# A change to a kernel

A Trainium2 kernel in Tile. Each change is traced through the code before it is run; then its result is given, and at the end why.

## The inputs

From the reference program:

~~~python
D_MODEL = 1024
BATCH = 1
SEQ = 1024
DEPTH = 1
CHUNK = 64
Q_BLOCK = 128
A_HEADS = 8
A_HEAD_DIM = 64
A_WIDTH = A_HEADS * A_HEAD_DIM
IDX_HEADS = 4
IDX_DIM = 64
TOPK_MAX = 256
REL_BUCKETS = 32
REL_MAX_DIST = 128
SSM_GROUPS = 16
SSM_GROUP_CH = 16
SSM_WIDTH = SSM_GROUPS * SSM_GROUP_CH
SSM_STATE = 64
DT_MIN = 0.001
DT_MAX = 0.1
MEM_TOKENS = 256
MEM_HEADS = 4
MEM_HEAD_DIM = 64
MEM_WIDTH = MEM_HEADS * MEM_HEAD_DIM
N_BRANCHES = 3
FFN_DIM = 2816
NORM_EPS = 1e-6
IN_SPLITS = (A_WIDTH, A_HEAD_DIM, A_HEAD_DIM, IDX_HEADS * IDX_DIM, IDX_DIM, IDX_HEADS,
             SSM_WIDTH, MEM_WIDTH, N_BRANCHES * D_MODEL)
W_IN_COLS = (A_WIDTH + 2 * A_HEAD_DIM + IDX_HEADS * IDX_DIM + IDX_DIM + IDX_HEADS
             + SSM_WIDTH + MEM_WIDTH + N_BRANCHES * D_MODEL)
kernel_name = 'hybrid_dsa_s5_memory_macaron_block'
~~~

The reference program's inputs, by name, type and shape:

~~~text
x: float32 [1, 1024, 1024]
mem: float32 [1, 256, 1024]
ffn1_norm: float32 [1, 1024]
ffn1_w_in: float32 [1, 1024, 5632]
ffn1_w_out: float32 [1, 2816, 1024]
mix_norm: float32 [1, 1024]
w_in: float32 [1, 1024, 4548]
a_q_gain: float32 [1, 64]
a_k_gain: float32 [1, 64]
rel_bias: float32 [32, 8]
w_o_a: float32 [1, 512, 1024]
ssm_lambda_re: float32 [1, 16, 64]
ssm_lambda_im: float32 [1, 16, 64]
ssm_log_dt: float32 [1, 16]
ssm_b_re: float32 [1, 16, 64, 16]
ssm_b_im: float32 [1, 16, 64, 16]
ssm_c_re: float32 [1, 16, 16, 64]
ssm_c_im: float32 [1, 16, 16, 64]
ssm_d: float32 [1, 256]
w_glu: float32 [1, 256, 2048]
mem_norm: float32 [1, 1024]
w_mem_kv: float32 [1, 1024, 512]
m_q_gain: float32 [1, 64]
m_k_gain: float32 [1, 64]
w_o_m: float32 [1, 256, 1024]
w_out: float32 [1, 1024, 1024]
ffn2_norm: float32 [1, 1024]
ffn2_w_in: float32 [1, 1024, 5632]
ffn2_w_out: float32 [1, 2816, 1024]
final_norm: float32 [1, 1024]
~~~

## The kernel

This version passes the check below. Parts that the changes do not touch are left out, as marked.

~~~python
from contextlib import ExitStack, contextmanager
import concourse.bass as bass
import concourse.tile as tile
from concourse import mybir
from concourse._compat import with_exitstack
F32 = mybir.dt.float32
F16 = mybir.dt.float16
BF = mybir.dt.bfloat16
I32 = mybir.dt.int32
AF = mybir.ActivationFunctionType
OP = mybir.AluOpType
AX = mybir.AxisListType
PSUM = bass.MemoryType.PSUM
DRAM = bass.MemoryType.DRAM
P = 128
S = 1024
D = 1024
ND = D // P
HT = 512
FFN = 2816
NF = FFN // P
EPS = 1e-6
SCALE_C = float(204 << 23)
INV_MUL = 2.0 ** 50
# ... lines 25 to 41 left out
def sp(ap):
    return ap.rearrange("p (a t) -> p a t", a=2)
class Engine:
    def __init__(self, model, name, engine):
        self.model, self.name, self.engine = model, name, engine
# ... lines 47 to 57 left out
    def __init__(self, nc):
        self.nc = nc
        self.t = {n: 0.0 for n in self.ENGINES}
        self.dma, self.end = 0.0, 0.0
        self.wrote, self.used, self.last, self.slots, self.ring, self.free = {}, {}, {}, {}, {}, set()
        for n in self.ENGINES:
            setattr(self, n, Engine(self, n, getattr(nc, n)))
    def tile(self, t, bufs):
        ring = self.slots.setdefault(t.tensor.slot_key(), [])
        ring.append(t.tensor.name)
        if len(ring) > bufs:
            self.ring[t.tensor.name] = self.last.get(ring[-bufs - 1], 0.0)
        return t
# ... lines 71 to 97 left out
        at = max([self.t[e]] + [self.ring.get(a.tensor.name, 0.0) for a in outs])
# ... lines 99 to 124 left out
    def __init__(self, model):
        self.model = model
        self.threads, self.ev, self.fired, self.stream = [], {}, [], None
# ... lines 128 to 130 left out
    def add(self, gen, prio):
        self.threads.append([prio, self.t, None, gen])
# ... lines 133 to 143 left out
        m.end = self.t
# ... lines 145 to 174 left out
class Seg:
    def __init__(self, parts, nk, cols, rows=None, mul=1.0, base=None, k0=0):
        self.parts, self.nk, self.cols, self.rows, self.mul, self.base, self.k0 = parts, nk, cols, rows, mul, base, k0
        self.n = nk * cols
    def ready(self, t):
        return self.rows is None or self.rows.n >= self.k0 + self.nk and t >= self.rows.at[self.k0 + self.nk - 1]
    def cuts(self):
        n, m = (self.n, S) if self.rows is None else (self.nk, max(1, S // 2 // self.cols))
        return [(c, min(n, c + m)) for c in range(0, n, m)]
    def of_rows(self, a):
# ... lines 185 to 191 stand in the diff
        for g in segs:
            self.steps += [(self.square, g, c0, c1) for c0, c1 in g.cuts()]
        self.mark["square"] = self.first = len(self.steps)
        for i, g in enumerate(segs):
            if g.rows is not None:
                self.steps.append((self.weigh, g))
            self.steps.append((self.scale, g))
            self.mark["scale", i] = len(self.steps)
            self.steps += [(self.split, g, c0, c1) for c0, c1 in g.cuts()]
            self.mark["split", i] = len(self.steps)
        self.last = len(self.steps)
    def load(self, _):
        kb, nc = self.kb, self.kb.nc
        self.f = nc.tile(kb.wst.tile([P, self.n], F32, name="wf", tag="wf"), 2)
        o = 0
        for g in self.segs:
            g.f = self.f[:, o:o + g.n]
            g.w = g.f.rearrange("p (k c) -> p k c", k=g.nk)
            g.o = o
            o += g.n
            for c0, src in g.parts:
                nc.sync.dma_start(g.w[:, :, c0:c0 + src.shape[1]], src.rearrange("(k p) c -> p k c", p=P))
    def square(self, g, c0, c1):
        kb, nc = self.kb, self.kb.nc
        if c0 == 0:
            g.ss = kb.small.tile([P, 3], F32, name="wss", tag="wss", bufs=8)
            g.nss = len(g.cuts()) if g.rows is None else 1
            if g.rows is not None:
                g.rq = kb.small.tile([P, g.nk], F32, name="wrq", tag="wrq", bufs=6)
        if g.rows is None:
            nc.scalar.activation(kb.junk(c1 - c0), g.f[:, c0:c1], AF.Square, accum_out=g.ss[:, c0 // S:c0 // S + 1])
            return
        for k in range(c0, c1):
            acc = g.rq[:, k:k + 1]
            if k % 2 and g.cols <= 256:
                nc.vector.scalar_tensor_tensor(kb.junk2(g.cols), g.w[:, k], 1.0, g.w[:, k], op0=OP.mult, op1=OP.mult,
                                               accum_out=acc)
            else:
                nc.scalar.activation(kb.junk(g.cols), g.w[:, k], AF.Square, accum_out=acc)
    def weigh(self, g):
        kb, nc = self.kb, self.kb.nc
        j = kb.small.tile([P, g.nk], F32, name="wj", tag="wj", bufs=2)
        nc.vector.scalar_tensor_tensor(j, g.rq, 1.0, g.of_rows(g.rows.inv2), op0=OP.mult, op1=OP.mult,
                                       accum_out=g.ss[:, 0:1])
    def scale(self, g):
        kb, nc = self.kb, self.kb.nc
        t = kb.small.tile([P, 3], F32, name="wsc", tag="wsc", bufs=12)
        kb.cross_pow2(g.ss, g.nss, t)
        g.s, g.inv = t[:, 1:2], t[:, 2:3]
        if g.base is None:
            nc.vector.tensor_scalar(g.inv, t[:, 0:1], INV_MUL * g.mul, None, op0=OP.mult)
        else:
            nc.vector.tensor_scalar(g.inv, t[:, 0:1], INV_MUL * g.mul, g.base, op0=OP.mult, op1=OP.mult)
        if g.rows is not None:
            g.sc = kb.small.tile([P, g.nk], F32, name="wrs", tag="wrs", bufs=6)
            nc.vector.tensor_scalar(g.sc, g.of_rows(g.rows.inv), g.s, None, op0=OP.mult)
        self.inv = self.segs[0].inv
# ... lines 249 to 255 stand in the diff
        g.hl = hl.rearrange("p (j k c) -> p j k c", j=2, k=g.nk)
        if g.rows is None:
            nc.scalar.activation(h[:, c0:c1], g.f[:, c0:c1], AF.Copy, scale=g.s)
            nc.vector.scalar_tensor_tensor(l[:, c0:c1], g.f[:, c0:c1], g.s, h[:, c0:c1], op0=OP.mult, op1=OP.subtract)
        else:
            for k in range(c0, c1):
                nc.scalar.activation(g.hl[:, 0, k], g.w[:, k], AF.Copy, scale=g.sc[:, k:k + 1])
# ... lines 263 to 268 stand in the diff
                and (f != self.scale or t >= self.kb.due("ms")))
    def behind(self, m):
        v = m.t["vector"]
        return v if self.steps[self.stage][0] in (self.weigh, self.scale) else max(m.t["scalar"], v)
    def go(self, mark=None):
        upto = self.last if mark is None else self.mark[mark]
        while self.stage < upto:
            self.step()
    def step(self):
        m = self.kb.nc
        f, *a = self.steps[self.stage]
        end, m.end = m.end, 0.0
# ... lines 281 to 290 stand in the diff
            self.blocks.append(b)
    def begin(self, w, segs=None):
        i = self.pos[id(w)]
        if i > self.seen + 1:
            yield f"block{i - 1}"
        if i > self.seen:
# ... lines 297 to 306 stand in the diff
        for j in range(max(self.seen, 0), min(self.seen + 4, len(self.blocks))):
            b = self.blocks[j]
            if b.stage == 0:
# ... lines 310 to 341 stand in the diff
        nc.vector.scalar_tensor_tensor(hl[:, 1], src, t[:, 2:3], hl[:, 0], op0=OP.mult, op1=OP.subtract)
        self.n, self.at[k] = k + 1, nc.t["vector"] + 0.12
    def x(self, half):
        return lambda i, k: self.t[k][:, i, half * HT:(half + 1) * HT]
class Builder:
    def __init__(self, ctx, tc):
        self.ctx, self.tc, self.nc = ctx, tc, Model(tc.nc)
        en = ctx.enter_context
        self.const = en(tc.tile_pool(name="const", bufs=1))
        self.small = en(tc.tile_pool(name="small", bufs=2))
        self.wst = en(tc.tile_pool(name="wst", bufs=2))
        self.whl = en(tc.tile_pool(name="whl", bufs=3))
        self.tmp = en(tc.tile_pool(name="tmp", bufs=2))
        self.ps, self.rings = None, {}
# ... lines 356 to 361 stand in the diff
        self.ones_b = self.const.tile([P, P], BF, name="ones_b")
        nc.vector.memset(self.ones_b, 1.0)
        io = self.t2("io").bitcast(I32)[:, 0:P]
        nc.gpsimd.iota(io, pattern=[[1, P]], base=0, channel_multiplier=-1)
        self.ident = self.const.tile([P, P], F32, name="ident")
# ... lines 367 to 369 left out
        self.ident_h = self.const.tile([P, P], F16, name="ident_h")
        nc.vector.tensor_copy(self.ident_h, self.ident)
        nc.scalar.activation(self.junk(1), self.ones[:, 0:1], AF.Square)
    def junk(self, n):
        return self.small.tile([P, S], F16, name="junk", tag="junk", bufs=1)[:, 0:n]
    def junk2(self, n):
        return self.small.tile([P, 256], F16, name="junk2", tag="junk2", bufs=1)[:, 0:n]
    @contextmanager
    def psum(self, name, mm, ms, lg=0, ao=0):
        with self.tc.tile_pool(name=name, bufs=1, space=PSUM) as self.ps:
            self.n_ps = {"mm": mm, "ms": ms, "lg": lg, "ao": ao}
            yield self.ps
    def bank(self, tag, dt=F32):
        n = self.n_ps[tag]
        t = self.nc.tile(self.ps.tile([P, 2048 // mybir.dt.size(dt)], dt, name=tag, tag=tag, bufs=n), n)
        self.rings[tag] = t.tensor.slot_key()
        return t
    def due(self, tag):
        ring, n = self.nc.slots.get(self.rings.get(tag), []), self.n_ps[tag]
        return self.nc.last.get(ring[-n], 0.0) if len(ring) >= n else 0.0
    def mm(self):
        return self.bank("mm")
    def ms(self):
        return self.bank("ms")
    def t2(self, name):
        return self.nc.tile(self.tmp.tile([P, HT], F32, name=name, tag="t2", bufs=4), 4)
# ... lines 396 to 406 left out
        for _ in range(3):
# ... lines 408 to 432 left out
    def mul(self, o, a, b):
# ... lines 434 to 442 left out
    def load_gains(self, gains):
        nc = self.nc
        n = len(gains)
        rows = self.small.tile([n * ND, P], F32, name="grow", bufs=1)
        for i, g in enumerate(gains):
            nc.scalar.dma_start(rows[i * ND:(i + 1) * ND], g.rearrange("o (k p) -> (o k) p", p=P))
        yield None
        pt = self.ms()
        nc.tensor.transpose(pt[:, 0:n * ND], rows, self.ident[:n * ND, :n * ND])
        self.gcol = self.const.tile([P, n, ND], F32, name="gcol")
# ... lines 453 to 459 stand in the diff
        a = self.small.tile([P, n], F32, name="gsa", bufs=1)
        s = self.small.tile([P, n], F32, name="gsb", bufs=1)
        self.pow2(pt[:, 0:n], a, s)
        nc.vector.tensor_scalar(self.ginv, a, INV_MUL, None, op0=OP.mult)
        self.gs = self.const.tile([P, n, ND], F32, name="gs")
        for i in range(n):
            nc.vector.tensor_scalar(self.gs[:, i], self.gcol[:, i], s[:, i:i + 1], None, op0=OP.mult)
# ... lines 467 to 484 left out
    def load_x(self, xs, xd, xt, v, gains, norm):
        nc = self.nc
        first = self.stream.blocks[0]
# ... lines 488 to 500 left out
            turn(0, k, ("lg", "mm", "ms")[k % 3], act if k % 2 else nc.vector.tensor_copy)
# ... lines 502 to 518 left out
            turn(1, k, "ms", act if k % 3 == 2 else nc.vector.tensor_copy)
# ... lines 520 to 522 left out
    def rstd_row(self, v, n_out):
        nc = self.nc
        n = HT // P
        t = self.small.tile([P, n], F32, name="nv", tag="nv", bufs=2)
        y = self.small.tile([P, n], F32, name="ny", tag="ny", bufs=2)
        nc.vector.tensor_scalar(t, v, 1.0 / D, EPS, op0=OP.mult, op1=OP.add)
        self.rsqrt(y, t, "n")
        yield "dep"
        pr = self.bank("lg")
        for i in range(n):
            nc.tensor.transpose(pr[:, i * P:(i + 1) * P], y[:, i:i + 1].to_broadcast([P, P]), self.ident)
        n_out.append(pr)
        yield "dep"
    def row_sums(self, ss):
        pt = self.ms()
        n = HT // P
        for i in range(n):
            self.nc.tensor.matmul(pt[:, i:i + 1], ss[:, i * P:(i + 1) * P], self.ones[:, 0:1], start=True, stop=True)
        return pt[:, 0:n]
    def norm_split(self, xa, half, sums, gi, name, xs=None):
# ... lines 543 to 548 left out
        hs = {}
        for k in range(ND + 1):
            if k < ND:
                hs[k] = self.t2("hs")
                nc.vector.scalar_tensor_tensor(sp(hs[k]), xa[:, k, :, half] if xs is None else sp(xs[k]), self.gs[:, gi, k:k + 1], sp(r),
                                               op0=OP.mult, op1=OP.mult)
            if k:
                o = hv[:, k - 1, :, half * HT:(half + 1) * HT]
                nc.scalar.activation(o[:, 0], hs[k - 1], AF.Copy)
                (nc.vector if k % 2 else nc.gpsimd).tensor_tensor(o[:, 1], hs.pop(k - 1), o[:, 0], op=OP.subtract)
                if k == 2:
                    soon = nc.end
# ... lines 561 to 566 stand in the diff
            nc.scalar.activation(sp(ss), x, AF.Square)
        else:
            sq = self.t2("sq")
            nc.scalar.activation(sp(sq), x, AF.Square)
            nc.vector.tensor_tensor(ss, ss, sq, op=OP.add)
    def matmul3(self, out, w, x, nk, swap=False, ks=None):
        nc = self.nc
        for k in range(nk) if ks is None else ks:
            for i, (a, b) in enumerate(((0, 0), (1, 0), (0, 1)) if swap else ((0, 0), (0, 1), (1, 0))):
                nc.tensor.matmul(out, w(a, k), x(b, k), start=k == 0 and i == 0, stop=k == nk - 1 and i == 2)
# ... lines 577 to 579 left out
        return o + [(i, h) for i in range(2, n) for h in range(2)]
    @staticmethod
    def tail_order(n, m):
        o = [(i, h) for i in range(n - m) for h in range(2)]
        return o + [(i, h) for h in range(2) for i in range(n - m, n)]
    def ffn_blocks(self, w_in, w_out, gi, rows):
# ... lines 586 to 596 stand in the diff
        gt = {}
        for i, (f, half) in enumerate(self.head_order(NF)):
            if i in (0, 2):
                yield f"h{name}.{half}"
            w = a[f]
            yield from self.stream.begin(w)
            g, u = self.mm(), self.bank("lg")
            for j, out in ((0, g), (1, u)):
                for k0 in range(0, ND, 4):
# ... lines 606 to 612 left out
            rows.more()
            if half == 0:
                gt[f] = pool.tile([P, 2, HT], F32, name="gt", tag="gt", bufs=2)
            si = self.t2("si")
            nc.scalar.activation(si, g, AF.Silu, scale=w.inv)
            nc.vector.scalar_tensor_tensor(gt[f][:, half], u, w.inv, si, op0=OP.mult, op1=OP.mult)
            if half == 1:
# ... lines 620 to 625 stand in the diff
        order = [(d, half, slice(0, HT)) for d, half in self.tail_order(ND, m)]
        d, half, _ = order.pop()
        order += [(d, half, slice(c0, c1)) for c0, c1 in zip(cut, cut[1:])]
        def x_in(i):
            if i < len(order) and order[i][:2] not in xo:
                t = xo[order[i][:2]] = new_xo()
                nc.scalar.dma_start(t, xd_in[order[i][:2]])
        def begun(d, half, s):
            w = blocks[d // per]
            c = (d % per) * P
            yield from self.stream.begin(w, 1)
            acc, x, t = self.mm()[:, s], rows.x(half), xo[d, half][:, s]
# ... lines 638 to 644 stand in the diff
                yield None
            nc.vector.scalar_tensor_tensor(t, acc, g.inv, t, op0=OP.mult, op1=OP.add)
        def ended(n, more):
            d, half, s = order[n]
            w = blocks[d // per]
            c = (d % per) * P
            rows.flush()
            yield from self.stream.begin(w)
            end, x, t = self.bank("lg")[:, s], rows.x(half), xo[d, half][:, s]
            g1 = w.segs[1]
# ... lines 655 to 668 left out
    def keep_x(self, name, xa, ss, xd_out):
        nc = self.nc
        def done(d, half, _, acc, w, xo):
# ... lines 672 to 699 left out
        up = pool.tile([P, 8, 256], F32, name="rup")
        nc.sync.dma_start(up, bass.AP(tensor=br.tensor, offset=br.offset, ap=[[1, P], [384, 8], [1, 256]]))
# ... lines 702 to 710 left out
    def cross_pow2(self, ss, n, t):
        nc = self.nc
        pt = self.ms()
        top = ss.bitcast(BF).rearrange("p (n h) -> p n h", h=2)[:, :, 1]
        for i in range(n):
            nc.tensor.matmul(pt[:, 0:1], self.ones_b, top[:, i:i + 1], start=i == 0, stop=i == n - 1)
        self.pow2(pt[:, 0:1], t[:, 0:1], t[:, 1:2])
    def key_parts(self, pool, k, n, out, scale=None):
# ... lines 719 to 742 left out
        wt = [pool.tile([P, ND, 256], F32, name="mw"), t.rearrange("p i d -> p (i d)").rearrange("p (k c) -> p k c", k=ND)]
        nc.gpsimd.dma_start(wt[0], w[:, 0:256].rearrange("(k p) c -> p k c", p=P))
        ss = self.small.tile([P, 2], F32, name="mss", bufs=1)
# ... lines 746 to 802 left out
        rows, ldt, d_t = tile_("rows", [16, P]), tile_("ldt", [8, 2]), tile_("d", [16, 16])
# ... lines 804 to 824 left out
        rows, ldt, bs, cs_in, d_t = self.s5_in
# ... lines 826 to 863 left out
        nc.scalar.activation(cth, th, AF.Sin, scale=0.5)
# ... lines 865 to 877 left out
        den, a1, f0, f1, u = s8("den"), s8("a1"), s8("f0"), s8("f1"), s8("u")
# ... lines 879 to 941 left out
        u2 = s8("u2")
# ... lines 943 to 1006 left out
    def tok_unit(self, w, n, tok, step=4):
# ... lines 1008 to 1011 left out
        for k0 in range(0, ND, step):
# ... lines 1013 to 1022 left out
        for k0 in range(0, ND, 2):
# ... lines 1024 to 1031 left out
        for half in range(2):
# ... lines 1033 to 1065 left out
        sc = self.small.tile([P, 3], F32, name="ksc", bufs=1)
# ... lines 1067 to 1109 left out
        thr, low, d, u, acc = tile_("thr", I32), tile_("low", I32), tile_("d", I32), tile_("u"), tile_("acc")
# ... lines 1111 to 1296 left out
        for half in range(2):
# ... lines 1298 to 1316 left out
        for half in range(2):
# ... lines 1318 to 1348 left out
        for k0 in range(0, len(cols), 4):
# ... lines 1350 to 1362 left out
        on = self.t2("on")[:, 0:nh * 64].rearrange("p (h d) -> p h d", h=nh)
# ... lines 1364 to 1382 left out
        st = {}
# ... lines 1384 to 1418 left out
        def out(t):
            self.out_turn(st.pop(t), qT[:, t])
# ... lines 1421 to 1430 left out
        st, zs, done, todo = {}, {}, [], []
# ... lines 1432 to 1506 left out
        def out(i):
            if "oh" in st:
                b, oh = st.pop("oh")
                self.out_turn(oh, qT[:, b])
# ... lines 1511 to 1514 left out
    def in_turn(self, n, logits, exps, turn, mix, out, need=None):
        t = self.nc.t
        end, turned, mixed = {}, {}, {}
# ... lines 1518 to 1538 left out
    def mixer_blocks(self, w_in, w_glu, w_o_a, w_o_m, w_out, gi):
        base = self.ginv[:, gi:gi + 1]
# ... lines 1541 to 1545 left out
        w["go"] = [WBlock(self, [Seg([(0, w_glu[:, 256 * i:256 * (i + 1)]), (256, w_glu[:, D + 256 * i:D + 256 * (i + 1)])],
                                     2, HT, w["y"], mul=0.25),
                                 Seg([(0, w_o_m[:, 256 * i:256 * (i + 1)])], 2, 256, base=self.mvs[:, 2:3]),
                                 Seg([(0, w_o_a[:, 256 * i:256 * (i + 1)])], 4, 256, base=self.vs[:, 2:3])], 4)
                   for i in range(4)]
        w["g12"] = [WBlock(self, [Seg([(P * j, w_in[:, 1476 + D * (j + 1) + P * i:1476 + D * (j + 1) + P * (i + 1)])
                                       for j in range(2)], ND, 2 * P, mul=0.5, base=base)], 4)
                    for i in range(ND)]
# ... lines 1554 to 1560 stand in the diff
        mx = self.mx = en.enter_context(tc.tile_pool(name="mx", bufs=1))
        qS = mx.tile([P, 8, 8, P], F16, name="qS")
        kS = mx.tile([P, 2, S], F16, name="kS")
        v = mx.tile([P, 8, 64], F32, name="v")
        qmS = mx.tile([P, 8, 4, P], F16, name="qmS")
        self.masks, self.wk = {}, {b: mx.tile([P, P * (b + 1)], F32, name=f"wk{b}") for b in range(2, 8)}
        self.pick, self.rank = mx.tile([P, S], F16, name="pick"), mx.tile([P, S], F16, name="rank")
        self.dump, self.masking = mx.tile([P, S], F16, name="dump"), False
# ... lines 1569 to 1579 left out
        def side():
            with tc.tile_pool(name="ix", bufs=1) as pool:
# ... lines 1582 to 1592 left out
            self.at = yx.enter_context(tc.tile_pool(name="at", bufs=1)).tile([P, 12 * HT], F32, name="at")
# ... lines 1594 to 1603 left out
        def gate(b, c, j, d):
# ... lines 1605 to 1620 left out
        for i, blocks in enumerate(TOPK_ACT):
# ... lines 1622 to 1626 left out
            yield from self.heads_main(w["qa"][j], hv, 4, f"qa{j}")
        yield from self.heads_main(w["qm"], hv, 4, "qm")
        yield "us"
        yield from self.s5_main(w["u"], hv)
        yield "gates"
# ... lines 1632 to 1639 stand in the diff
        def g_in(n):
            if n < 2 * ND:
                gates[n] = room(3 * (n % 3), 3)
                nc.gpsimd.dma_start(gates[n], gd[:, n // 2, n % 2].rearrange("j p t -> p j t"))
        self.stream.BACKLOG = 3
        g_in(0)
        g_in(1)
        late = []
        for n in range(2 * ND):
# ... lines 1649 to 1653 left out
            gb, ga = self.bank("lg"), self.mm()
# ... lines 1655 to 1681 left out
            def rest(d=d, half=half, wa=wa, po=po, ta=ta, sb=sb):
                m = mt[d][:, half]
                nc.scalar.activation(m, po, AF.Copy, scale=wa.inv)
                nc.vector.scalar_tensor_tensor(m, ta, 1.0, m, op0=OP.add, op1=OP.mult)
                nc.gpsimd.tensor_tensor(m, m, sb, op=OP.add)
                if half == 1:
                    w["m"].put(d, mt[d].rearrange("p h t -> p (h t)"))
            late.append(rest)
            yield None
        w["out"][0].go(("split", 0))
# ... lines 1692 to 1702 stand in the diff
        late, sums = [], {}
        def between():
            if late:
                turn(*late.pop())
        def turn(d, half, c, xn):
            n = (c.stop - c.start) // P
            t0 = (half * HT + c.start) // P
            pt = self.bank("lg")
# ... lines 1711 to 1733 left out
        def done(d, half, c, acc, w, xo):
# ... lines 1735 to 1742 left out
def tile_hybrid_block(ctx, tc, x, mem, ffn1_norm, ffn1_w_in, ffn1_w_out, mix_norm, w_in, a_q_gain, a_k_gain, rel_bias,
# ... lines 1744 to 1747 left out
    kb = Builder(ctx, tc)
    nc, const, sched, stream = kb.nc, kb.const, kb.sched, kb.stream
    ctx.enter_context(kb.psum("ps", 2, 3, 2, 1))
    xa = const.tile([P, ND, 2, 2, HT // 2], F32, name="xa")
    nc.free.add(xa.tensor.name)
    ss = [const.tile([P, HT], F32, name=f"ss{h}") for h in range(2)]
    xd = [kb.dram.tile([ND, 2, P, HT], F32, name=f"xd{i}") for i in range(3)]
    for n in ("vs", "mvs"):
        setattr(kb, n, const.tile([P, 3], F32, name=n))
    for n in ("kss", "vss"):
# ... lines 1758 to 1768 stand in the diff
    lp = ld.enter_context(tc.tile_pool(name="ld", bufs=1))
    xt = [lp.tile([P, D], F32, name="xt", tag="xt", bufs=S // P) for i in range(S // P)]
    x_in = lambda e, i: e.dma_start(xt[i], x[0, i * P:(i + 1) * P])
    gains = kb.load_gains([ffn1_norm, mix_norm, ffn2_norm, final_norm, mem_norm])
    next(gains)
    for i in range(4):
        x_in(nc.sync if i < 2 else nc.scalar, i)
    a1[0].go("load")
# ... lines 1777 to 1780 left out
    def setup():
# ... lines 1782 to 1784 left out
        norm = [kb.norm_split(xa, h, lambda h=h: v[h], 0, "1", xs[h]) for h in range(2)]
# ... lines 1786 to 1788 left out
        kb.gga, kb.ca = kb.head_gains(a_q_gain, a_k_gain, "ga")
        kb.ggm, kb.cm = kb.head_gains(m_q_gain, m_k_gain, "gm")
        with tc.tile_pool(name="si", bufs=1) as pool:
            kb.s5_load(pool, ssm_lambda_re[0], ssm_lambda_im[0], ssm_log_dt[0], ssm_b_re[0], ssm_b_im[0], ssm_c_re[0],
                       ssm_c_im[0], ssm_d[0])
            with tc.tile_pool(name="sv", bufs=1) as pool:
                yield from kb.mem_kv(pool, mem[0], w_mem_kv[0])
            with tc.tile_pool(name="su", bufs=1) as pool:
                yield from kb.bias_strip(rel_bias, pool)
            with tc.tile_pool(name="sw", bufs=1) as pool:
# ... lines 1799 to 1801 left out
    def before(f):
        if f == 12 and g1.pool is pa:
            yield "setup"
            g1.pool = st.enter_context(tc.tile_pool(name="g2", bufs=1))
    def main():
        yield from kb.ffn_in("1", pa, a1, g1, xa, before)
        for h in range(2):
            sched.add(kb.norm_split(xa, h, lambda h=h: kb.row_sums(ss[h]), 1, "2"), 0)
# ... lines 1810 to 1824 stand in the diff
    sched.run()
_INS = ["x", "mem", "ffn1_norm", "ffn1_w_in", "ffn1_w_out", "mix_norm", "w_in", "a_q_gain", "a_k_gain", "rel_bias",
        "w_o_a", "ssm_lambda_re", "ssm_lambda_im", "ssm_log_dt", "ssm_b_re", "ssm_b_im", "ssm_c_re", "ssm_c_im",
        "ssm_d", "w_glu", "mem_norm", "w_mem_kv", "m_q_gain", "m_k_gain", "w_o_m", "w_out", "ffn2_norm",
        "ffn2_w_in", "ffn2_w_out", "final_norm"]
_OUTS = [((1, S, D), "float32")]
def kernel(**inputs):
# ... lines 1832 to 1838 left out
    for name in _INS:
        a = _np.ascontiguousarray(inputs[name])
        arrays[f"in_{name}_dram"] = a
        args.append(nc.dram_tensor(f"in_{name}_dram", a.shape, _mybir.dt.from_np(a.dtype), kind="ExternalInput").ap())
    for i, (shape, dtype) in enumerate(_OUTS):
        dt = _mybir.dt.from_np(_np.dtype(dtype))
        args.append(nc.dram_tensor(f"out_{i}_dram", shape, dt, kind="ExternalOutput").ap())
# ... lines 1846 to 1850 left out
~~~

## The check

Each version is built for the chip and then run in the instruction-level simulator with its race detector on. The run must end, and the outputs must be finite and agree with the reference within bounds. A version can fail by a data race, a semaphore race, a deadlock, NaN or inf, wrong values, a read of memory that it has not written, or a refusal by the build. The simulator fills memory that was never written with NaN and refuses most reads of bytes that still belong to an earlier tile. Tile gives a tile its slot at its first write; tiles of one tag take their slots in the order in which the code first writes them, while other ready work may be reordered; a deadlock over slots is found when the kernel is built.

## Change 1, to the kernel above

~~~diff
--- before.py
+++ after.py
@@ -185,7 +185,7 @@
         return a[:, self.k0:self.k0 + self.nk]
 class WBlock:
     def __init__(self, kb, segs, uses):
-        self.kb, self.segs, self.uses = kb, segs, uses
+        self.kb, self.segs, self.uses, self.takes = kb, segs, uses, 1
         self.n = sum(g.n for g in segs)
         self.stage, self.at = 0, 0.0
         self.steps, self.mark = [(self.load, None)], {"load": 1}
@@ -249,7 +249,8 @@
     def split(self, g, c0, c1):
         kb, nc = self.kb, self.kb.nc
         if g is self.segs[0] and c0 == 0:
-            self.parts = nc.tile(kb.whl.tile([P, 2 * self.n], F16, name="wh", tag="wh"), 3)
+            self.parts = kb.stream.take(self, 2 * self.n)
+            self.takes -= 1
         n = g.n
         hl = self.parts[:, 2 * g.o:2 * g.o + 2 * n]
         h, l = hl[:, 0:n], hl[:, n:2 * n]
@@ -263,6 +264,9 @@
                 nc.vector.scalar_tensor_tensor(g.hl[:, 1, k], g.w[:, k], g.sc[:, k:k + 1], g.hl[:, 0, k],
                                                op0=OP.mult, op1=OP.subtract)
         self.hl = self.segs[0].hl
+    def taking(self):
+        f, *a = self.steps[self.stage]
+        return f == self.split and a[0] is self.segs[0] and a[1] == 0
     def can(self, t):
         f, g = self.steps[self.stage][:2]
         return (t >= self.at and (f not in (self.weigh, self.scale) or g.ready(t))
@@ -281,10 +285,103 @@
         f(*a)
         self.stage += 1
         self.at, m.end = m.end, max(end, m.end if f == self.split else 0.0)
+class Use:
+    def __init__(self, uses):
+        self.uses = uses
+class SBlock(WBlock):
+    HALF = ND // 2 * P
+    FORMS = {"A11": (0, 0), "A12": (0, 1), "S1": (0, 2), "S2": (0, 3), "A22": (1, 0), "S3": (1, 1), "S4": (1, 2)}
+    def __init__(self, kb, gate, up, base):
+        self.kb, self.src, self.base, self.takes = kb, (gate, up), base, 2
+        self.use, self.hl = [Use(1), Use(1)], [None, None]
+        self.stage, self.at, self.sums_at = 0, 0.0, 0.0
+        self.steps = [(self.load, None), (self.sums, 0), (self.square, 0), (self.square, 1), (self.sums, 1), (self.scale, 0)]
+        self.first = len(self.steps) - 1
+        self.mark = {"load": 1}
+        self.steps += [(self.split, 0, 0)]
+        self.mark["head"] = len(self.steps)
+        self.steps += [(self.split, 0, 1), (self.split, 1, 0), (self.split, 1, 1)]
+        self.last = len(self.steps)
+        self.prev = None
+    @property
+    def uses(self):
+        return sum(u.uses for u in self.use)
+    def load(self, _):
+        kb, nc = self.kb, self.kb.nc
+        self.f = nc.tile(kb.wst.tile([P, 4 * self.HALF], F32, name="wf", tag="wf"), 2)
+        for i, src in enumerate(self.src):
+            o = self.f[:, 2 * i * self.HALF:2 * (i + 1) * self.HALF]
+            nc.sync.dma_start(o.rearrange("p (k c) -> p k c", k=ND), src.rearrange("(k p) c -> p k c", p=P))
+    def a(self, i):
+        return self.f[:, i * self.HALF:(i + 1) * self.HALF]
+    def sums(self, i):
+        kb, nc = self.kb, self.kb.nc
+        H = self.HALF
+        if i == 0:
+            self.s = kb.sums.tile([P, 4 * H], F32, name="wsum", tag="wsum")
+        s1, s2, s3, s4 = (self.s[:, j * H:(j + 1) * H] for j in range(4))
+        add = lambda o, x, y, op: nc.gpsimd.tensor_tensor(o, x, y, op=op)
+        if i == 0:
+            add(s1, self.a(2), self.a(3), OP.add)
+            add(s2, s1, self.a(0), OP.subtract)
+        else:
+            add(s3, self.a(0), self.a(2), OP.subtract)
+            add(s4, self.a(1), s2, OP.subtract)
+    def square(self, i):
+        kb, nc = self.kb, self.kb.nc
+        if i == 0:
+            self.ss = kb.small.tile([P, 3], F32, name="wss", tag="wss", bufs=8)
+        n = 2 * self.HALF
+        nc.scalar.activation(kb.junk(n), self.f[:, i * n:(i + 1) * n], AF.Square, accum_out=self.ss[:, i:i + 1])
+    def scale(self, _):
+        kb, nc = self.kb, self.kb.nc
+        t = kb.small.tile([P, 3], F32, name="wsc", tag="wsc", bufs=12)
+        kb.cross_pow2(self.ss, 2, t)
+        self.sc, self.inv = t[:, 1:2], t[:, 2:3]
+        nc.vector.tensor_scalar(self.inv, t[:, 0:1], INV_MUL, self.base, op0=OP.mult, op1=OP.mult)
+    def split(self, i, j):
+        kb, nc = self.kb, self.kb.nc
+        H = self.HALF
+        n = (4, 3)[i] * H
+        if j == 0:
+            self.hl[i] = kb.stream.take(self.use[i], 2 * n).rearrange("p (j c) -> p j c", j=2)
+            self.takes -= 1
+        c0, src = (((0, self.f[:, 0:2 * H]), (2 * H, self.s[:, 0:2 * H])),
+                   ((0, self.a(3)), (H, self.s[:, 2 * H:4 * H])))[i][j]
+        h, l = (self.hl[i][:, q, c0:c0 + src.shape[1]] for q in range(2))
+        nc.scalar.activation(h, src, AF.Copy, scale=self.sc)
+        nc.vector.scalar_tensor_tensor(l, src, self.sc, h, op0=OP.mult, op1=OP.subtract)
+    def form(self, name):
+        i, j = self.FORMS[name]
+        return lambda q, k: self.hl[i][:, q, j * self.HALF + k * P:j * self.HALF + (k + 1) * P]
+    def taking(self):
+        f, *a = self.steps[self.stage]
+        return f == self.split and a[1] == 0
+    def can(self, t):
+        f, *a = self.steps[self.stage]
+        if f == self.sums and (self.kb.sums is None or self.prev is not None and self.prev.stage < self.prev.last):
+            return False
+        if f == self.split and a != [0, 0] and t < self.sums_at:
+            return False
+        return t >= self.at and (f != self.scale or t >= self.kb.due("ms"))
+    def behind(self, m):
+        f = self.steps[self.stage][0]
+        return m.t["gpsimd"] if f == self.sums else m.t["vector"] if f == self.scale else max(m.t["scalar"], m.t["vector"])
+    def step(self):
+        m = self.kb.nc
+        f, *a = self.steps[self.stage]
+        end, m.end = m.end, 0.0
+        f(*a)
+        self.stage += 1
+        if f == self.sums:
+            self.sums_at = m.end
+        else:
+            self.at = m.end
+        m.end = max(end, m.end if f == self.split else 0.0)
 class Stream:
     BACKLOG = 3.0
     def __init__(self, sched):
-        self.sched, self.blocks, self.seen, self.pos = sched, [], -1, {}
+        self.sched, self.blocks, self.seen, self.pos, self.ring = sched, [], -1, {}, []
     def add(self, blocks):
         for b in blocks:
             self.pos[id(b)] = len(self.blocks)
@@ -297,10 +394,17 @@
             assert i == self.seen + 1
             self.seen = i
             self.sched.ev[f"block{i}"] = self.sched.t
-        w.go(None if segs is None else ("split", segs - 1))
+        w.go(("split", segs - 1) if isinstance(segs, int) else segs)
     @staticmethod
     def end(w):
         w.uses -= 1
+    def room(self):
+        return len(self.ring) < 3 or self.ring[-3].uses == 0
+    def take(self, user, n):
+        assert self.room()
+        self.ring.append(user)
+        kb = self.kb
+        return kb.nc.tile(kb.whl.tile([P, n], F16, name="wh", tag="wh"), 3)
     def prep(self):
         m = self.sched.model
         t = self.sched.t
@@ -310,32 +414,35 @@
                 if j < 2 or self.blocks[j - 2].stage == self.blocks[j - 2].last:
                     b.step()
             while 0 < b.stage < b.last and b.can(t) and b.behind(m) < t + self.BACKLOG:
-                if b.stage == b.first + 1 and j > 2 and self.blocks[j - 3].uses:
+                if b.taking() and not (self.room() and (j == 0 or self.blocks[j - 1].takes == 0)):
                     break
                 b.step()
 class Rows:
-    def __init__(self, kb, nk, tag, pool=None):
-        self.kb, self.nk, self.tag, self.pool, self.t = kb, nk, tag, pool, {}
+    def __init__(self, kb, nk, tag, pool=None, slot=None):
+        self.kb, self.nk, self.tag, self.pool, self.t, self.slot = kb, nk, tag, pool, {}, slot or (lambda k: k)
         self.inv = kb.const.tile([P, nk], F32, name=tag + "i")
         self.inv2 = kb.const.tile([P, nk], F32, name=tag + "j")
         self.n, self.at, self.late = 0, {}, []
-    def put(self, k, src):
-        self.late += [self.steps(k, src)]
+    def put(self, k, src, mul=None):
+        self.late += [self.steps(k, src, mul)]
         self.more()
     def more(self):
         self.late = [g for g in self.late if next(g, 0) is None]
     def flush(self):
         while self.late:
             self.more()
-    def steps(self, k, src):
+    def steps(self, k, src, mul):
         kb, nc = self.kb, self.kb.nc
         t = kb.small.tile([P, 3], F32, name="rsc", tag="rsc", bufs=4)
-        hl = self.t[k] = self.pool.tile([P, 2, S], F16, name=self.tag, tag=f"{self.tag}{k}")
+        hl = self.t[k] = self.pool.tile([P, 2, S], F16, name=self.tag, tag=f"{self.tag}{self.slot(k)}")
         nc.scalar.activation(kb.junk(S), src, AF.Square, accum_out=t[:, 0:1])
         yield None
         kb.pow2(t[:, 0:1], t[:, 1:2], t[:, 2:3])
         inv = self.inv[:, k:k + 1]
-        nc.vector.tensor_scalar(inv, t[:, 1:2], INV_MUL, None, op0=OP.mult)
+        if mul is None:
+            nc.vector.tensor_scalar(inv, t[:, 1:2], INV_MUL, None, op0=OP.mult)
+        else:
+            nc.vector.tensor_scalar(inv, t[:, 1:2], INV_MUL, mul, op0=OP.mult, op1=OP.mult)
         nc.vector.tensor_tensor(self.inv2[:, k:k + 1], inv, inv, op=OP.mult)
         nc.scalar.activation(hl[:, 0], src, AF.Copy, scale=t[:, 2:3])
         yield None
@@ -356,6 +463,7 @@
         self.dram = en(tc.tile_pool(name="dram", bufs=1, space=DRAM))
         self.sched = Sched(self.nc)
         self.stream = self.sched.stream = Stream(self.sched)
+        self.stream.kb, self.sums = self, None
         nc = self.nc
         self.ones = self.const.tile([P, P], F32, name="ones")
         nc.vector.memset(self.ones, 1.0)
@@ -453,7 +561,7 @@
         nc.vector.tensor_copy(self.gcol, pt[:, 0:n * ND])
         ss = self.small.tile([P, n], F32, name="gss", bufs=1)
         for i in range(n):
-            nc.vector.scalar_tensor_tensor(self.junk2(ND), self.gcol[:, i], 1024.0, self.gcol[:, i], op0=OP.mult,
+            nc.vector.scalar_tensor_tensor(self.junk2(ND), self.gcol[:, i], 4096.0, self.gcol[:, i], op0=OP.mult,
                                            op1=OP.mult, accum_out=ss[:, i:i + 1])
         pt = self.ms()
         nc.tensor.matmul(pt[:, 0:n], self.ones, ss, start=True, stop=True)
@@ -561,6 +669,53 @@
                 if k == ND:
                     self.sched.ev[f"h{name}.{half}"] = soon
                 yield max(self.sched.t, nc.t["vector"] - 2.5) if half else None
+    def norm_forms(self, xa, half, sums, gi, name, F):
+        nc = self.nc
+        yield f"x{name}.{half}"
+        out = []
+        yield from self.rstd_row(sums(), out)
+        r = out[0]
+        h = lambda k, i: xa[:, k, :, i]
+        K = ND // 2
+        def norm(k):
+            nc.vector.scalar_tensor_tensor(h(k, half), h(k, half), self.gs[:, gi, k:k + 1], sp(r), op0=OP.mult, op1=OP.mult)
+        def parts(form, k, x, e):
+            o = F[form][:, k]
+            nc.scalar.activation(sp(o[:, 0]), x, AF.Copy)
+            e.tensor_tensor(sp(o[:, 1]), x, sp(o[:, 0]), op=OP.subtract)
+        def pace():
+            return max(self.sched.t, nc.t["vector"] - 2.5)
+        if half == 0:
+            for k in range(ND + 1):
+                if k < ND:
+                    norm(k)
+                if k:
+                    q = k - 1
+                    parts("B11" if q < K else "B21", q % K, h(q, 0), nc.vector if q % 2 else nc.gpsimd)
+                    yield None
+            self.sched.ev[f"h{name}.0"] = max(nc.t["vector"], nc.t["gpsimd"])
+            return
+        sub = lambda e, o, x, y: e.tensor_tensor(o, x, y, op=OP.subtract)
+        for k in range(K):
+            norm(k)
+            sub(nc.gpsimd, h(k, 0), h(k, 1), h(k, 0))
+            norm(k + K)
+            yield pace()
+        for k in range(K):
+            t2 = sp(self.t2("hs"))
+            sub(nc.vector, t2, h(k + K, 1), h(k, 0))
+            parts("T2", k, t2, nc.vector)
+            sub(nc.gpsimd, h(k + K, 0), h(k + K, 0), t2)
+            yield pace()
+        self.sched.ev[f"f{name}.T2"] = nc.t["vector"]
+        for form, src in (("T1", lambda k: h(k, 0)), ("T3", lambda k: h(k, 1)), ("T4", lambda k: h(k + K, 0)),
+                          ("B22", lambda k: h(k + K, 1))):
+            for k in range(K):
+                if form == "T3":
+                    sub(nc.gpsimd, h(k, 1), h(k + K, 1), h(k, 1))
+                parts(form, k, src(k), nc.vector)
+                yield pace()
+            self.sched.ev[f"f{name}.{form}"] = nc.t["vector"]
     def square_add(self, ss, x, first):
         nc = self.nc
         if first:
@@ -586,11 +741,24 @@
         a = [WBlock(self, [Seg([(0, w_in[:, f * P:(f + 1) * P]), (P, w_in[:, FFN + f * P:FFN + (f + 1) * P])], ND, 2 * P,
                                base=self.ginv[:, gi:gi + 1])], 2) for f in range(NF)]
         return a, [self.out_block(w_out[:, d * P:(d + 1) * P], rows, 2) for d in range(ND)]
-    def out_block(self, w, rows, uses):
+    def out_block(self, w, rows, uses, first=0):
         n = rows.nk - 2
-        cuts = ((0, n), (n, 2))
+        return self.rows_block(w, rows, uses, ((first, n - first), (n, 2)))
+    def rows_block(self, w, rows, uses, cuts):
         return WBlock(self, [Seg([(0, w[k0 * P:(k0 + nk) * P])], nk, w.shape[1], rows, mul=0.5, k0=k0)
                              for k0, nk in cuts], uses)
+    def sblocks(self, w_in, w_out, gi, rows, chunks):
+        a = [SBlock(self, w_in[:, f * P:(f + 1) * P], w_in[:, FFN + f * P:FFN + (f + 1) * P], self.ginv[:, gi:gi + 1])
+             for f in range(NF)]
+        for p, q in zip(a, a[1:]):
+            q.prev = p
+        cols = [w_out[:, 2 * d * P:2 * (d + 1) * P] for d in range(ND // 2)]
+        b = [[self.rows_block(w, rows, 4, [(r0, r1 - r0)]) for w in cols] for r0, r1 in chunks[:-1]]
+        b.append([self.out_block(w, rows, 4, chunks[-1][0]) for w in cols])
+        order = []
+        for (r0, r1), blocks in zip(chunks, b):
+            order += a[max(r0 + 1, 0) if r0 else 0:min(r1 + 1, NF)] + blocks
+        return a, b, order
     def ffn_in(self, name, pool, a, rows, xa, before=None):
         nc = self.nc
         hv = self.hview(xa)
@@ -620,6 +788,101 @@
                 rows.put(f, gt[f].rearrange("p h t -> p (h t)"))
                 rows.flush()
             yield None
+    def ffn_strassen(self, name, rows, a, b, F, ring, chunks, xd):
+        nc = self.nc
+        st = {}
+        def product(out, w, form, x, on):
+            for k in range(ND // 2):
+                for i, (p, q) in enumerate(((0, 0), (0, 1), (1, 0))):
+                    nc.tensor.matmul(out, w.form(form)(p, k), F[x][:, k, q], start=not on and k == 0 and i == 0,
+                                     stop=k == ND // 2 - 1 and i == 2, skip_group_check=True)
+        def head1(f):
+            w = a[f]
+            yield from self.stream.begin(w, "head")
+            s = st[f] = {}
+            s["b1"], s["a"] = self.mm(), ring()
+            product(s["b1"], w, "A11", "B11", False)
+            nc.scalar.activation(s["a"], s["b1"], AF.Copy)
+            yield None
+        def head2(f):
+            w, s = a[f], st[f]
+            product(s["b1"], w, "A12", "B21", True)
+            s["si"] = ring()
+            nc.scalar.activation(s["si"], s["b1"], AF.Silu, scale=w.inv)
+            yield None
+        def body(f, need=None, heads=True):
+            w, s = a[f], st[f]
+            w.go()
+            if need:
+                yield need.format("T2")
+            b2, b3 = self.bank("lg"), self.bank("ao")
+            product(b2, w, "S2", "T2", False)
+            u2, u3 = ring(), ring()
+            nc.vector.tensor_tensor(u2, b2, s["a"], op=OP.add)
+            yield need.format("T1") if need else None
+            product(b3, w, "S1", "T1", False)
+            yield None
+            if heads:
+                yield from head2(f)
+            w.use[0].uses -= 1
+            if need:
+                yield need.format("T3")
+            product(b2, w, "S3", "T3", True)
+            nc.vector.tensor_tensor(u3, b2, s["a"], op=OP.add)
+            rows.more()
+            yield need.format("T4") if need else None
+            b4 = self.bank("lg")
+            c22 = s["a"]
+            nc.vector.tensor_tensor(c22, b3, u3, op=OP.add)
+            product(b4, w, "A22", "T4", False)
+            nc.vector.tensor_tensor(u3, b4, u3, op=OP.add)
+            gt = st[f] = ring("gt")
+            nc.gpsimd.tensor_tensor(gt[:, 0:HT], u3, s["si"], op=OP.mult)
+            yield need.format("B22") if need else None
+            product(b3, w, "S4", "B22", True)
+            w.use[1].uses -= 1
+            nc.vector.tensor_tensor(u2, b3, u2, op=OP.add)
+            nc.scalar.activation(u2, u2, AF.Silu, scale=w.inv)
+            nc.gpsimd.tensor_tensor(gt[:, HT:2 * HT], c22, u2, op=OP.mult)
+            yield None
+        def put(f):
+            rows.put(f, st.pop(f), a[f].inv)
+            rows.flush()
+        def out(blocks, r0, r1):
+            xo = {}
+            def x_in(i):
+                if i < 2 * ND:
+                    xo[i] = ring("xo")
+                    nc.scalar.dma_start(xo[i], xd[i // 2, i % 2])
+            x_in(0)
+            for i in range(2 * ND):
+                x_in(i + 1)
+                w, c = blocks[i // 4], i // 2 % 2 * P
+                yield from self.stream.begin(w)
+                g, acc, x, t = w.segs[0], self.mm(), rows.x(i % 2), xo.pop(i)
+                for k0 in range(0, g.nk, 4):
+                    self.matmul3(acc, lambda j, k: g.hl[:, j, k, c:c + P], lambda j, k: x(j, r0 + k), g.nk,
+                                 ks=range(k0, min(k0 + 4, g.nk)))
+                    yield None
+                self.stream.end(w)
+                nc.vector.scalar_tensor_tensor(t, acc, g.inv, t, op0=OP.mult, op1=OP.add)
+                nc.sync.dma_start(xd[i // 2, i % 2], t)
+        yield f"h{name}.0"
+        for f in range(2):
+            yield from head1(f)
+        for f in range(2):
+            yield from head2(f)
+        for f in range(2):
+            yield from body(f, "f" + name + ".{}" if f == 0 else None, False)
+            put(f)
+        c = 0
+        for f in range(2, NF):
+            yield from head1(f)
+            yield from body(f)
+            if f == chunks[c][1] and c < len(chunks) - 1:
+                yield from out(b[c], *chunks[c])
+                c += 1
+            put(f)
     def out_stage(self, blocks, rows, new_xo, xd_in, per, m, done, first=1, cut=(0, HT), between=None):
         nc = self.nc
         xo = {}
@@ -638,7 +901,7 @@
             g = w.segs[0]
             cuts = [0, *range(2, g.nk, 2), g.nk]
             for k0, k1 in zip(cuts, cuts[1:]):
-                self.matmul3(acc, lambda i, k: g.hl[:, i, k, c:c + P], lambda i, k: x(i, k)[:, s], g.nk, ks=range(k0, k1))
+                self.matmul3(acc, lambda i, k: g.hl[:, i, k, c:c + P], lambda i, k: x(i, g.k0 + k)[:, s], g.nk, ks=range(k0, k1))
                 rows.more()
                 if k0 == 4 and between is not None:
                     between()
@@ -1554,7 +1817,7 @@
         w["out"] = [self.out_block(w_out[:, 256 * i:256 * (i + 1)], w["m"], 4) for i in range(4)]
         order = [w["qi"], w["kv"], w["qa"][0], w["g0"][0], w["qa"][1], w["g0"][1], w["qm"]] + w["g0"][2:] + [w["u"]]
         return w, order + w["g12"] + w["go"] + w["out"]
-    def mixer(self, w, xa, ss, xd_in, xd_out):
+    def mixer(self, w, xa, ss, xd_in, xd_out, after):
         nc, tc, sched = self.nc, self.tc, self.sched
         hv = self.hview(xa)
         en = ExitStack()
@@ -1632,8 +1895,8 @@
         yield "oa.1"
         nc.free.discard(xa.tensor.name)
         yx.close()
-        pool = en.enter_context(tc.tile_pool(name="m3", bufs=1))
-        w["m"].pool = pool
+        m3 = ExitStack()
+        w["m"].pool = m3.enter_context(tc.tile_pool(name="m3", bufs=1, side="right"))
         heads = lambda t, half: lambda i, k: t[:, 4 * half:4 * half + 4, 2 * k + i]
         gates, mt, xf = {}, {}, xa.rearrange("p k a h t -> p (k a h t)")
         room = lambda i, n: xf[:, i * HT:(i + n) * HT].rearrange("p (j t) -> p j t", j=n)
@@ -1692,11 +1955,13 @@
         late.pop()()
         self.stream.BACKLOG = 3
         nc.free.add(xa.tensor.name)
-        xo = iter([qS[:, i % 8].rearrange("p h t -> p (h t)").bitcast(F32) for i in range(2 * ND)])
+        en.close()
+        xo, F = after()
+        xo = iter([xo[i % 8] for i in range(2 * ND)])
         for h in range(2):
-            sched.add(self.norm_split(xa, h, lambda h=h: self.row_sums(ss[h]), 2, "3"), 0)
+            sched.add(self.norm_forms(xa, h, lambda h=h: self.row_sums(ss[h]), 2, "3", F), 0)
         yield from self.out_stage(w["out"], w["m"], lambda: next(xo), xd_in, 2, 4, self.keep_x("3", xa, ss, xd_out), 4)
-        en.close()
+        m3.close()
     def final(self, xa, ss, gb, out):
         nc = self.nc
         xt = xa.rearrange("p k a h t -> p (k a h t)").rearrange("p (i n) -> p i n", i=S // P)
@@ -1758,11 +2023,12 @@
         setattr(kb, n, const.tile([P, 8], F32, name=n))
     kb.wi = const.tile([P, 2, 8, 4], F32, name="wi")
     kb.ginv = const.tile([P, 5], F32, name="ginv")
-    g1, g2 = Rows(kb, NF, "G"), Rows(kb, NF, "H")
+    chunks = [(0, 8), (8, 15), (15, 22)]
+    g1, g2 = Rows(kb, NF, "G"), Rows(kb, NF, "H", slot=lambda k: k - max(r0 for r0, _ in chunks if r0 <= k))
     a1, b1 = kb.ffn_blocks(ffn1_w_in[0], ffn1_w_out[0], 0, g1)
-    a2, b2 = kb.ffn_blocks(ffn2_w_in[0], ffn2_w_out[0], 2, g2)
+    a2, b2, order2 = kb.sblocks(ffn2_w_in[0], ffn2_w_out[0], 2, g2, chunks)
     mw, order = kb.mixer_blocks(w_in[0], w_glu[0], w_o_a[0], w_o_m[0], w_out[0], 1)
-    stream.add(a1 + b1 + order + a2 + b2)
+    stream.add(a1 + b1 + order + order2)
     st, ld = ExitStack(), ExitStack()
     pa = st.enter_context(tc.tile_pool(name="g1", bufs=1))
     g1.pool = pa
@@ -1810,15 +2076,32 @@
         xo = lambda: pa.tile([P, 2, HT], F32, name="xo", tag="gt", bufs=2)[:, 0]
         yield from kb.out_stage(b1, g1, xo, xd[0], 1, 2, kb.keep_x("2", xa, ss, xd[1]))
         st.close()
-        yield from kb.mixer(mw, xa, ss, xd[1], xd[2])
-        with tc.tile_pool(name="g3", bufs=1) as pool:
-            g2.pool = pool
-            yield from kb.ffn_in("3", pool, a2, g2, xa)
-            gb = pool.tile([P, 2, HT], F32, name="gb", tag="gt", bufs=2).rearrange("p h t -> p (h t)")
+        with ExitStack() as en:
+            F = {}
+            def after():
+                pool = en.enter_context(tc.tile_pool(name="g3", bufs=1, reuse_waits="tile"))
+                kb.sums = pool
+                for n in ("B11", "B21", "T2", "T1", "T3", "T4", "B22"):
+                    F[n] = pool.tile([P, ND // 2, 2, HT], F16, name="F" + n)
+                return [F[n][:, k].rearrange("p j t -> p (j t)").bitcast(F32) for n in ("T3", "T4") for k in range(4)], F
+            yield from kb.mixer(mw, xa, ss, xd[1], xd[2], after)
+            nc.free.discard(xa.tensor.name)
+            pool = g2.pool = en.enter_context(tc.tile_pool(name="g4", bufs=1, reuse_waits="tile"))
+            tiles = xa.rearrange("p k a h t -> p (k a h t)").rearrange("p (i t) -> p i t", t=HT)
+            n = {"post": 0, "gt": 0, "xo": 0}
+            def ring(kind="post"):
+                n[kind] += 1
+                i = n[kind] - 1
+                if kind == "gt":
+                    i = 8 + 2 * (i % 2)
+                    return tiles[:, i:i + 2].rearrange("p i t -> p (i t)")
+                return tiles[:, i % 8 if kind == "post" else 12 + i % 4]
+            yield from kb.ffn_strassen("3", g2, a2, b2, F, ring, chunks, xd[2])
+            gb = pool.tile([P, 2, HT], F32, name="gb", tag="H7").rearrange("p h t -> p (h t)")
             nc.scalar.dma_start(gb, final_norm.to_broadcast([P, D]))
             xo = lambda: kb.t2("xo")
             done, between = kb.final(xa, ss, gb, out[0])
-            yield from kb.out_stage(b2, g2, xo, xd[2], 1, 2, done, cut=(0, HT // 2, HT), between=between)
+            yield from kb.out_stage(b2[-1], g2, xo, xd[2], 2, 1, done, cut=(0, HT // 2, HT), between=between)
             between()
     sched.add(setup(), 1)
     sched.add(main(), 3)
~~~

### Trace

1. Hunks in order.
- `WBlock` gains `takes`; `split` gets its "wh" tile from `stream.take`.
- `SBlock` holds gate and up weights, four sums ("wsum") and two "wh" tiles.
- `Stream` gains `ring`, `room` and `take`; `begin` accepts a mark name.
- `Rows` gains `slot` and a `mul` for its inverse.
- The gain constant goes from 1024 to 4096.
- `norm_forms` writes seven F16 forms and rewrites `xa` in place.
- `out_block`, `rows_block` and `sblocks` cut the FFN rows at 8, 15 and 22.
- `ffn_strassen` uses "mm", "lg" and "ao" banks plus a `ring` of scratch.
- `out_stage` indexes rows by `g.k0 + k`.
- The mixer closes its pools early and borrows T3/T4 as `xo`.
- `main` opens g3 and g4 and views `xa` as 16 scratch tiles.

2. Algebra of the weights. `a(0)`..`a(3)` are A11, A12, A21, A22, each 4*128 = 512 columns. The code forms s1 = A21+A22, s2 = s1-A11, s3 = A11-A21, s4 = A12-s2. `FORMS` puts A11, A12, S1, S2 in `hl[0]` and A22, S3, S4 in `hl[1]`, matching the sources in `split`. These are the Winograd sums.

3. Algebra of the activations. `h(k,0)` becomes B12-B11 = T1, `t2` is B22-T1 = T2, `h(k+K,0)` becomes B21-T2 (the negative of the usual T4), and `h(k,1)` becomes B22-B12 = T3. In `body`, u2 = P6+P1, u3 = P1+P6+P7, c22 = u3+P5, C21 = u3+P4 (sign already turned) and C12 = u2+P5+P3. Every quadrant comes out right.

4. Is accumulation after a read of the bank legal? b1 gets A11·B11 with `start` on its first matmul, ScalarE copies it, then A12·B21 runs with `start=False`. The Trainium skill (PSUM) says only TensorE changes the has_written bits and permits a synchronised read in mid-group. Each group has its own bank, so no other start clears the bits. The GpSimd multiplies take only SBUF operands.

5. "wh" slots in the prologue. Take users run a0.0, a0.1, a1.0, then a1.1, which needs `ring[-3]` = a0.0 at zero. `body(0)` drops that use after S1 and A12 are read, so `assert self.room()` holds. For f = 2, a2.0 looks back at a0.1 and a2.1 at a1.0, both finished.

6. Could a1 allocate "wsum" before a0 has split its sums? `begin(a[1], "head")` runs a1's sums regardless of `prev`. By then a0 had the tail of the mixer's output stage for its steps, since `room()` opens as out1 and out2 finish. The deciding scheduler lines are left out; for f >= 2 the preceding `body` ends in `w.go()`, so the hazard is confined to the prologue.

7. Row slots. k = 0..7 map to H0..H7, 8..14 to H0..H6, 15..21 to H0..H6. `out(b[0])` is traced at f = 8 before `put(8)`, and `out(b[1])` at f = 15 before `put(15)`. Block order a[0:9], b0, a[9:16], b1, a[16:22], b2 agrees with the begins. `gb` on tag H7 is 4096 bytes, as is a row. The second segment's indexing in `ended` is left out.

8. Borrowed `xo`. F[T3] and F[T4] give 8 buffers of 2*512*2 = 2048 bytes = 512 F32. Half 1 writes T3 and T4 only after event "x3.1", behind the last output tile. That closes.

9. Scratch in `xa`. `tiles = xa.rearrange("p k a h t -> p (k a h t)")` cut by 512 makes tile 2k+a hold `xa[:, k, a]`, both halves of the tokens. `ring()` returns `tiles[:, i % 8]`, so "post" tiles 0..7 are k = 0..3, "gt" tiles 8..11 are k = 4, 5, and "xo" tiles are k = 6, 7. Is `xa` dead when the ring first writes it?

10. First trips. `ffn_strassen` waits only for `h3.0`, set once half 0 has made B11 and B21. `head1(0)` does `s["b1"], s["a"] = self.mm(), ring()`, then `nc.scalar.activation(s["a"], s["b1"], AF.Copy)` into tile 0 = `xa[:,0,0]`. `head1(1)` writes tile 1 = `xa[:,0,1]`; `head2(0)` and `head2(1)` write tiles 2 and 3 = k 1. All four precede `yield need.format("T2")`.

11. What half 1 still needs. It starts at "x3.1", which depends on the last output tile. It then goes through `rstd_row` (two "dep" yields), `norm(0)` on `h(0,1)`, `sub` into `h(0,0)`, the T2 loop reading `h(k,0)`, and `parts("T1", k, h(k,0))` after the T2 event. T3 reads `h(k,1)` later still. So k = 0 and 1 of both halves are live through T1 and T3, while the main thread is already runnable on `h3.0`. No line makes `head1` wait for any of these.

12. Does Tile repair this? It orders accesses to the same bytes in traced order. If `head1(0)`'s copy is traced first, `norm(0)` and the T forms read product values instead of x. Were it traced later, the copy would merely wait. For all T1 and T3 reads to be traced first, half 1 would have to run almost entirely before four short heads. The waits on T2, T1, T3, T4 and B22 inside `body(0)` exist because it does not.

13. Second instance. `body(0)` writes `gt[:, 0:HT]` (tile 8 = `xa[:,4,0]`) before `yield need.format("B22")`, although the B22 form still reads `h(4,1)` from those bytes. u2 and u3 in tiles 4 and 5 (k = 2) are written after T2, before T1 and T3 are split.

14. Nature of the failure. Accesses are ordered, so there is no data race. The bytes were written and `xa` is one live tile, so no uninitialised read. The clobbering values are raw products and Silu results, probably in the low thousands beside h of a few units. An overflow of F16 in the forms is possible but not established; most of the effect is finite and grossly wrong T1, T2 and T3 for contraction blocks 0 and 1.

15. Weighing. Algebra, PSUM groups, row slots and weight slots hold on the printed lines. The leading fault is `ring()` handing out live parts of `xa` from `head1(0)` on, expected on any schedule that overlaps heads with half 1. An infinity is the second possibility. The forecast is finite output that misses the reference.

Verdict before the run: it gives wrong values (chance of passing: 17 in 100).

### Result

The version produced NaN or inf.

~~~text
NonfiniteError: FT3_15409 has 32334 nonfinite elements, 49.3377685546875%
~~~

## Trying a fix

Steps 10 to 13 found it. `FT3_15409` has 32334 nonfinite of 65536 elements, likely `u2` in tile 4, half of `h(2,1)`. Early scratch must leave live `xa`; idle row slots H4 to H7 suffice. Squares of unscaled `gt` would likewise overflow F16 `junk`, so that view becomes bfloat16.

~~~diff
--- before.py
+++ after.py
@@ -436,5 +436,5 @@
         t = kb.small.tile([P, 3], F32, name="rsc", tag="rsc", bufs=4)
         hl = self.t[k] = self.pool.tile([P, 2, S], F16, name=self.tag, tag=f"{self.tag}{self.slot(k)}")
-        nc.scalar.activation(kb.junk(S), src, AF.Square, accum_out=t[:, 0:1])
+        nc.scalar.activation(kb.junk(S).bitcast(BF), src, AF.Square, accum_out=t[:, 0:1])
         yield None
         kb.pow2(t[:, 0:1], t[:, 1:2], t[:, 2:3])
@@ -2090,7 +2090,16 @@
             tiles = xa.rearrange("p k a h t -> p (k a h t)").rearrange("p (i t) -> p i t", t=HT)
             n = {"post": 0, "gt": 0, "xo": 0}
+            early = {}
+            def spare(j):
+                if j not in early:
+                    early[j] = pool.tile([P, 2 * HT], F32, name="early", tag=f"H{4 + j}")
+                return early[j]
             def ring(kind="post"):
                 n[kind] += 1
                 i = n[kind] - 1
+                if kind == "post" and i < 6:
+                    return spare(i // 2)[:, i % 2 * HT:(i % 2 + 1) * HT]
+                if kind == "gt" and i == 0:
+                    return spare(3)[:, 0:2 * HT]
                 if kind == "gt":
                     i = 8 + 2 * (i % 2)
~~~

The six scratch tiles and the `gt` of block 0 no longer touch `xa` before the B22 event; later trips start after it. The early tiles are 4096 bytes, as rows are, and their last uses are traced before `put(4)`, so neither space nor slot order changes. The bfloat16 view holds the squares of unscaled products. What remains is a shift in the modelled schedule around "wsum", or wrong values from left-out lines such as those in `ended`. Chance of passing: 70 in 100.

The patched version passed the check.

The pass bears out the overlap in `xa`, which the second hunk of the patch cures. The first hunk changes only the view of `junk`, which no instruction reads, so it cannot have removed the reported failure. The patched version was not run on a chip. Heads and half 1 still overlap. Which write reached FT3 stays open. "would likewise overflow" is a guess: the size rests on `pow2`, whose lines are left out, no earlier run reached such a `put`, and no run tested the bfloat16 view alone.

## Why change 1 failed

Tile keeps the traced order of accesses to the same bytes, so a reader traced after a write gets the written value. Scratch must therefore avoid bytes that another thread has still to read, or its write must be traced after that read. Before the change `ffn_in` took its scratch from "t2" and "gt" tiles outside `xa`. The patch restores that for the first six "post" requests and the first "gt"; the seventh comes in `body(1)`, after `body(0)` has waited for B22. The same instructions would spoil the values on a chip too (not run).

The trace in hindsight. Step 14 went wrong; the cause in steps 9 to 13 stands, apart from the `u3` of step 13. It called an F16 overflow "possible but not established" without working out the size. The printed code warned against that: the Silu needs `scale=w.inv` to bring `b1` to real units, while the copy into `s["a"]` has none, and `u2` adds to it a product of T2, which the heads' writes can already have spoiled. Step 15 ranked an infinity second on that guess.

Step 13 is right about the first "gt" in tile 8 and about `u2` in tile 4, but false about `u3` in tile 5: `body(0)` first writes `u3` after `yield need.format("T3")`, when T1 and T3 are already split and no form reads k = 2 again for those two. B22 reads `h(k + K, 1)`, which is k = 4 and up. Step 6 also misplaces `w.go()`: `body` begins with it and does not end in it, though the call still comes before the next `head1`. Step 6's open question on "wsum" lies in code the patch leaves alone, and the patched version passed.

To carry over. When scratch is carved from a live buffer, compare the first write of each scratch index with the last read of those bytes by every other thread. If a reader casts them to F16, check whether the scratch holds unscaled products before forecasting finite values.
